# A change to a kernel

A Trainium2 kernel in raw Bass. Each change is traced through the code before it is run; then its result is given, and at the end why.

## The inputs

From the reference program:

~~~python
D_MODEL = 1024
BATCH = 1
SEQ = 512
DEPTH = 2
HEAD_DIM = 64
NSA_HEADS = 16
NSA_GROUPS = 2
NSA_HPG = NSA_HEADS // NSA_GROUPS
NSA_WIDTH = NSA_HEADS * HEAD_DIM
CMP_BLOCK = 32
CMP_STRIDE = 16
CMP_HIDDEN = 2 * HEAD_DIM
SEL_BLOCK = 64
SEL_TOPK = 8
WINDOW = 512
SEL_Q_BLOCK = 64
FOX_HEADS = 16
FOX_WIDTH = FOX_HEADS * HEAD_DIM
Q_BLOCK = 128
ROPE_THETA = 10000.0
RMS_EPS = 1e-6
NEG_INF = -1e30
FORCED_SCORE = 1e4
SPLITS = (
    NSA_WIDTH,
    3 * 2 * NSA_GROUPS * HEAD_DIM,
    3 * NSA_HEADS,
    NSA_WIDTH,
    FOX_WIDTH,
    FOX_WIDTH,
    FOX_WIDTH,
    FOX_HEADS,
    FOX_WIDTH,
    2 * D_MODEL,
)
IN_COLS = sum(SPLITS)
kernel_name = 'nsa_fox_gated_hybrid'
_drawn_inputs = setup_inputs
def setup_inputs(seed: int = 0) -> dict:
    key = jax.random.key(seed)
    ks = jax.random.split(key, 14)
    f32 = jnp.float32
    def nrm(k, shape, scale):
        return jax.random.normal(k, shape, f32) * scale
    return {
        'x': nrm(ks[0], (BATCH, SEQ, D_MODEL), 1.0),
        'norm_g': 1.0 + nrm(ks[1], (DEPTH, D_MODEL), 0.01),
        'w_in': nrm(ks[2], (DEPTH, D_MODEL, IN_COLS), D_MODEL ** -0.5),
        'b_forget': jax.random.uniform(ks[3], (DEPTH, FOX_HEADS), f32, 1.0, 5.0),
        'cmp_pe_k': nrm(ks[4], (DEPTH, CMP_BLOCK, HEAD_DIM), 0.1),
        'cmp_w1_k': nrm(ks[5], (DEPTH, CMP_BLOCK * HEAD_DIM, CMP_HIDDEN), (CMP_BLOCK * HEAD_DIM) ** -0.5),
        'cmp_w2_k': nrm(ks[6], (DEPTH, CMP_HIDDEN, HEAD_DIM), CMP_HIDDEN ** -0.5),
        'cmp_pe_v': nrm(ks[7], (DEPTH, CMP_BLOCK, HEAD_DIM), 0.1),
        'cmp_w1_v': nrm(ks[8], (DEPTH, CMP_BLOCK * HEAD_DIM, CMP_HIDDEN), (CMP_BLOCK * HEAD_DIM) ** -0.5),
        'cmp_w2_v': nrm(ks[9], (DEPTH, CMP_HIDDEN, HEAD_DIM), CMP_HIDDEN ** -0.5),
        'w_proj_nsa': nrm(ks[10], (DEPTH, NSA_WIDTH, D_MODEL), NSA_WIDTH ** -0.5),
        'w_proj_fox': nrm(ks[11], (DEPTH, FOX_WIDTH, D_MODEL), FOX_WIDTH ** -0.5),
        'w_out': nrm(ks[12], (DEPTH, D_MODEL, D_MODEL), D_MODEL ** -0.5),
        'final_g': 1.0 + nrm(ks[13], (D_MODEL,), 0.01),
    }
def setup_inputs(seed=0):
    import zlib
    import numpy as np
    out = dict(_drawn_inputs(seed))
    spreads = {}
    factors = {'norm_g': 8.0,
     'cmp_pe_k': 8.0,
     'cmp_w1_k': 2.826,
     'cmp_w2_k': 2.778,
     'cmp_pe_v': 4.951,
     'final_g': 5.485}
    for name, (base, spread) in spreads.items():
        noise = np.random.default_rng([zlib.crc32(name.encode()), seed]).standard_normal(out[name].shape)
        drawn = base * np.exp(spread * noise) if base else spread * noise
        out[name] = __import__('jax').numpy.asarray(drawn.astype(out[name].dtype))
    for name, factor in factors.items():
        out[name] = (out[name] * factor).astype(out[name].dtype)
    return out
~~~

## The kernel

This version passes the check below. Parts that the changes do not touch are left out, as marked.

~~~python
from contextlib import ExitStack
import numpy as np
import concourse.bass as bass
from concourse import mybir
F32 = mybir.dt.float32
F32R = mybir.dt.float32r
ALU = mybir.AluOpType
ACT = mybir.ActivationFunctionType
AX_X = mybir.AxisListType.X
P = 128
T = 512
D = 1024
DEPTH = 2
HD = 64
HEADS = 16
PAIRS = HEADS // 2
GROUPS = 2
KT = D // P
QT = T // P
CMP_BLOCK, CMP_STRIDE = 32, 16
N_CMP = (T - CMP_BLOCK) // CMP_STRIDE + 1
N_PAD = 32
GF = 4 * HEADS
CJ = CMP_BLOCK // 2
# ... lines 25 to 42 left out
U_CYCLE, U_MERGE, U_OUT, U_ALL = 10, 56, 88, 96
# ... lines 44 to 49 left out
GAINS, PLACES = (DEPTH + 1) * KT, 2 * DEPTH * CJ
# ... lines 51 to 63 left out
    def __init__(self, last=False):
        self.last = last
# ... lines 66 to 82 left out
        self.l, self.i, self.g, self.first, self.last = l, i, g, first, last
# ... lines 84 to 110 left out
def bass_trunk(nc, x, norm_g, w_in, b_forget, pe_k, w1_k, w2_k, pe_v, w1_v, w2_v, w_nsa, w_fox,
               w_out, final_g, rope_c, rope_s, out):
    ctx = ExitStack()
    with ctx:
# ... lines 115 to 121 left out
        u_hi = sb("u_hi", [P, KT, T], F32R)
# ... lines 123 to 131 left out
        ident = sb("ident", [P, P])
# ... lines 133 to 137 left out
        gains = sb("gains", [P, GAINS + PLACES])
        squared = sb("squared", [P, QT])
        rstd_t = sb("rstd_t", [P, QT])
        b_f = sb("b_f", [P, DEPTH])
# ... lines 142 to 170 left out
        with ExitStack() as own_place:
            scope.append(own_place)
            xT = sb("xT", [P, KT, T])
# ... lines 174 to 220 left out
        with ExitStack() as own:
# ... lines 222 to 225 left out
            x_nat = sb("x_nat", [P, QT, D])
            o_nat = sb("o_nat", [P, QT, D])
            o_t = sb("o_t", [P, 2, T])
            gain_rows = sb("gain_rows", [P, P])
            scope.pop()
        c_pe = gains[:, GAINS:GAINS + PLACES].rearrange("p (a l j) -> p a l j", a=2, l=DEPTH)
        gf_raw = o_t[:, 0, :].rearrange("p (k c) -> p k c", k=KT)
        x_dram = nc.dram_tensor("x_scratch", [P, KT, T], F32, kind="Internal").ap()
        f_dram = nc.dram_tensor("f_scratch", [HEADS, 2, T], F32R, kind="Internal").ap()
        acc = [psum(f"acc{n}", [P, T]) for n in range(2)]
        scores = [psum(f"scores{n}", [P, T]) for n in range(2)]
        turned = [psum(f"turned{n}", [P, T]) for n in range(2)]
# ... lines 238 to 243 stand in the diff
        kf_first = sem("kf_first")
        gains_landed = sem("gains_landed")
        places_landed = sem("places_landed")
        places_turned = sem("places_turned")
        places_done = sem("places_done")
        gains_turned = sem("gains_turned")
        gains_done = sem("gains_done")
        x_landed = [sem(f"x_landed{n}") for n in range(4)]
        x_turned = sem("x_turned")
        x_done = sem("x_done")
# ... lines 254 to 260 stand in the diff
        w_hi_done = sem("w_hi_done")
        w_lo_done = sem("w_lo_done")
        unit_mm = sem("unit_mm")
        sq_done = sem("sq_done")
        sq_added = sem("sq_added")
# ... lines 266 to 272 left out
        u_hi_done = sem("u_hi_done")
        u_lo_done = [sem("u_lo_even"), sem("u_lo_odd")]
# ... lines 275 to 286 left out
        c_raw_done = sem("c_raw_done")
# ... lines 288 to 360 left out
        def cycles(eng, l, body, unrolled=False):
# ... lines 362 to 371 left out
            body(Cycle(l, PAIRS - 1, 1, last=True))
# ... lines 373 to 380 left out
        def gain(n, k):
            return gains[:, KT * n + k:KT * n + k + 1]
# ... lines 383 to 386 left out
        def strided(pt, half, first, n):
            ap = pt[:, half, first:first + 384 * n] if first + 384 * n <= PT_COLS else None
            if ap is not None:
# ... lines 390 to 392 left out
        def turned_tiles(s, qt):
            bank = turned[s % 2][:, 0:P * (qt + 1)]
# ... lines 395 to 397 left out
        def _(sp):
            def load(src, l, col, width, half, par, free=None):
                sp.wait_ge(w_lo_done, 2 * half + par + 1 if free is None else free)
                apart(sp)
                sp.dma_start(w_raw[:, par:par + 1, :, 0:width],
                             src[:, bass.ds(l, 1), :, bass.ds(col, width)]).then_inc(w_landed[par], 16)
# ... lines 404 to 411 left out
            for n in range(4):
# ... lines 413 to 415 left out
                sp.dma_start(x_nat[:, :, cols], x[0].rearrange("(i p) d -> p i d", p=P)[:, :, cols]
                             ).then_inc(x_landed[n], 16)
            for l in range(DEPTH):
# ... lines 419 to 445 left out
                half, last = base + U_CYCLE // 2 + 3 * (PAIRS - 1), P * (PAIRS - 1)
                load(w_view, l, C_QB + last, P, half, 0)
                load(w_view, l, C_KB + last, P, half, 1)
                load(w_view, l, C_VB + last, P, half + 1, 0)
                load(w_view, l, C_ZB + last, P, half + 1, 1)
# ... lines 451 to 475 left out
        def _(pool):
            pool.memset(ident[:, :], 0.0).then_inc(consts, 1)
            pool.memset(ones[:, :], 1.0).then_inc(consts, 1)
            pool.wait_ge(consts, 2)
            pool.affine_select(out=ident[:, :], in_=ident[:, :], compare_op=ALU.not_equal, fill=1.0,
# ... lines 481 to 503 left out
            def rotate(l, n, src, to=q_rope):
# ... lines 505 to 510 left out
                pool.tensor_tensor(to[:, :], src[:, :], cosT[:, :], ALU.mult).then_inc(rope_parts, 1)
# ... lines 512 to 554 left out
            def scale_step(pair, s):
# ... lines 556 to 560 left out
                if branch is None:
# ... lines 562 to 566 left out
            def body(cycle):
# ... lines 568 to 576 left out
                at(CYCLE_STEPS + 1 if cycle.last else 16 + LAG_PV + 2, lambda: gate_output(cycle.nsa))
                if cycle.last:
                    at(CYCLE_STEPS + LAG_PV, lambda: gate_output(cycle.fox))
                else:
                    at(plan.end[2] + 4, lambda: q_sin(l * 10 + 3 + i))
                    at(plan.end[2] + 5, lambda: q_sum(l * 10 + 3 + i))
                for s in range(max([plan.slots] + [k + 1 for k in todo])):
                    if s < plan.slots and s - LAG_SCALE < CYCLE_STEPS and cycle.step(s - LAG_SCALE):
                        scale_step(*cycle.step(s - LAG_SCALE))
# ... lines 586 to 591 stand in the diff
                pool.dma_start(x_dram, xT[:, :, :]).then_inc(x_saved, 16)
                pool.wait_ge(x_saved, 16 * (l + 1))
                apart(pool)
                pool.memset(c_blk[:, :, :, :, N_CMP:N_PAD].rearrange("p a j g n -> p (a j g) n"),
                            0.0).then_inc(pads, 1)
# ... lines 597 to 619 left out
                pool.dma_start(xT[:, :, :], x_dram).then_inc(x_back, 16)
        @block.scalar
        def _(act):
            elsewhere = [0]
            def split_hi(half, par, width=P, wait=True):
                act.wait_ge(w_landed[par], 16 * (half + 1 - elsewhere[0]))
                if wait:
                    act.wait_ge(unit_mm, 2 * half + par - 1)
                act.activation(w_hi[:, par, :, 0:width], w_raw[:, par, :, 0:width],
                               ACT.Copy).then_inc(w_hi_done, 1)
            def square(n, k):
                act.wait_ge(x_done, X_DVE + KT * (n - 1) + k + 1)
# ... lines 632 to 639 stand in the diff
                act.wait_ge(var_done, n + 1)
                to = rstd_t if n == 0 else rstd
                act.activation(to[:, :], to[:, :], ACT.Sqrt).then_inc(std_done, 1)
            def swap_copy(c, places=range(4), c_prev=True, src=q_raw):
                if 0 in places:
# ... lines 645 to 647 left out
                for n in places:
                    to = 32 * (n ^ 1)
                    ins = act.activation(q_swap[to:to + 32, :], src[32 * n:32 * n + 32, :], ACT.Copy)
                if 3 in places:
                    ins.then_inc(swap_done, 1)
            def q_round(heads, waits, src=q_rope):
                for s, value in waits:
                    act.wait_ge(s, value)
                for h in heads:
                    ins = act.activation(q_nsa[own(h), h, :], src[own(h), :], ACT.Copy)
                if 1 in heads:
                    ins.then_inc(part_hi_done, 1)
            def qf_round(waits, heads=(0, 1)):
                for s, value in waits:
                    act.wait_ge(s, value)
                for h in heads:
                    ins = act.activation(q_fox[own(h), h, :, :],
                                         qk_raw[own(h), :].unsqueeze(1).broadcast_to([HD, 2, T]), ACT.Copy)
                if 1 in heads:
                    ins.then_inc(part_hi_done, 1)
            def kf_round(waits, heads=(0, 1)):
                for s, value in waits:
                    act.wait_ge(s, value)
                for h in heads:
                    for rows in (own(h), other(h)):
                        ins = act.activation(kf_hi[rows, h, :], qk_raw[own(h), :], ACT.Copy)
# ... lines 674 to 677 left out
            def k_round(src, places, waits):
                for s, value in waits:
                    act.wait_ge(s, value)
                for h, (b, stream) in enumerate(places):
                    for rows in (own(h), other(h)):
                        ins = act.activation(kk_hi[rows, b, stream, :], src[own(h), :], ACT.Copy)
                ins.then_inc(part_hi_done, 1)
            def v_round(n, to):
                act.wait_ge(v_turned, n + 1)
                act.activation(to, misc[:, :].rearrange("p (k s d) -> p s k d", k=QT, s=2),
                               ACT.Copy).then_inc(v_hi_done, 1)
            def z_tanh_of(r, b):
                act.wait_ge(z_raw_done, r + 2)
                act.wait_ge(z_done, r + 1)
                act.activation(z_th[:, :], z_silu[:, b, :], ACT.Tanh, scale=0.5).then_inc(z_th_done, 1)
            def gate_tanh(l, e, par):
                act.wait_ge(m_raw_done, 2 * (KT * l + e) + par + 1)
                act.activation(m_th[:, e % 2, par, :], m_th[:, e % 2, par, :], ACT.Tanh, scale=0.5)\
                    .then_inc(m_th_done, 1)
            def body(cycle):
# ... lines 698 to 701 left out
                for slot, units in plan.begin.items():
                    for u in units:
                        at(slot, lambda u=u: split_hi(*cycle.unit(u + 1)))
                qk = 2 * (l * PAIRS + i)
                if cycle.first or cycle.last:
# ... lines 707 to 710 left out
                if cycle.last:
# ... lines 712 to 716 left out
                if not cycle.last:
# ... lines 718 to 722 left out
                v, z = (2, 3) if cycle.last else (3, 4)
# ... lines 724 to 727 left out
                def exp_step(pair, s):
# ... lines 729 to 731 left out
                    act.activation(prob[:, ring, 0:width], prob[:, ring, 0:width], ACT.Exp,
                                   bias=row_max[:, ring:ring + 1], scale=-1.0,
                                   accum_out=row_sum[:, ring:ring + 1]).then_inc(s_exp, 1)
                def hi_step(pair, s):
# ... lines 736 to 739 left out
                    act.activation(pt_tiles(pt_hi, a, qt), turned_tiles(s, qt), ACT.Copy)\
                        .then_inc(pt_hi_done, 1)
                def lower_half(pair, h):
                    act.wait_ge(pv_mm, pair.a0 + pair.steps // QT // 2 * (h + 1))
                    act.activation(o_low[:, h, :], o_pair[HD:2 * HD, :], ACT.Copy, scale=0.5).then_inc(o_low_done, 1)
# ... lines 745 to 750 left out
                if cycle.last:
# ... lines 752 to 757 left out
                def cmp_exponent():
                    act.wait_ge(cmp_pool, 3 * m + 1)
                    act.activation(pc[:, :, :], pc[:, :, :], ACT.Exp, scale=SCALE).then_inc(cmp_exp, 1)
                def cmp_copy():
                    act.wait_ge(cmp_turned, m + 1)
                    act.activation(pc_t[0:2 * N_PAD, :], misc[0:2 * N_PAD, :], ACT.Copy).then_inc(cmp_pt_hi, 1)
                at(3, cmp_exponent)
                at(6, cmp_copy)
                for s in range(max([plan.slots] + [k + 1 for k in todo])):
                    if s < CYCLE_STEPS:
                        exp_step(*cycle.step(s))
                    if s < plan.slots and s - LAG_TURN < CYCLE_STEPS and cycle.step(s - LAG_TURN):
# ... lines 770 to 801 stand in the diff
                act.activation(gf_w[:, :, 0:GF], gf_raw[:, :, :], ACT.Copy).then_inc(w_hi_done, 2)
                elsewhere[0] += 1
            gf_high(0)
            for n in range(4):
                act.wait_ge(x_landed[n], 16)
            for qt in range(QT - 1):
                act.activation(o_nat[:, qt, :], x_nat[:, qt, :], ACT.Square,
                               accum_out=squared[:, qt:qt + 1]).then_inc(sq_summed, 1)
            for to, src in ((cosT[:, :], rope_c), (sinT[:, :], rope_s)):
                act.dma_start(to, src).then_inc(rope_landed, 16)
# ... lines 812 to 815 left out
            for l in range(DEPTH):
# ... lines 817 to 819 left out
                def compression_source(a):
                    act.wait_ge(c_raw_done, 2 * l + a + 1)
                    for g in range(GROUPS):
                        for par in range(2):
                            src = c_raw[own(g), a, :].rearrange("d (m a) -> d a m", a=2)
                            ins = act.activation(c_src[own(par), a, g, :], src[:, par, :], ACT.Copy)
                    ins.then_inc(c_src_done, 1)
                def compression_tanh(a):
                    act.wait_ge(c_hid_mm, 2 * l + a + 1)
                    act.activation(c_th[:, a, :], turned[a][:, 0:GROUPS * N_PAD], ACT.Tanh, scale=0.5)\
                        .then_inc(c_th_done, 1)
                if l:
                    split_hi(*kv(1))
# ... lines 833 to 835 left out
                split_hi(*kv(4), wait=False)
                act.wait_ge(unit_mm, 2 * half0 + 2)
                split_hi(*kv(5), wait=False)
                act.wait_ge(unit_mm, 2 * half0 + 4)
                act.activation(gf_low[:, :], o_pair[GF:P, :], ACT.Copy).then_inc(gf_low_done, 1)
# ... lines 841 to 843 left out
                act.activation(g_th[:, :], gf[0:3 * HEADS, :], ACT.Tanh, scale=0.5)\
                    .then_inc(g_th_done, 1)
                act.wait_ge(f_step, 6 * l + 2)
                act.activation(f_b[F_ROWS, :], f_b[F_ROWS, :], ACT.Exp, scale=-1.0).then_inc(f_exp, 1)
                split_hi(*kv(6))
# ... lines 849 to 851 left out
                split_hi(*kv(7))
# ... lines 853 to 857 left out
                act.activation(f_hi[F_ROWS, :], f_b[F_ROWS, :], ACT.Copy).then_inc(f_exp, 1)
                compression_tanh(1)
                swap_copy(l * 10 + 2, (0, 1), src=qk_raw)
                split_hi(*kv(8))
                swap_copy(l * 10 + 2, (2, 3), src=qk_raw)
                split_hi(*kv(9))
                k_round(q_rope, [(0, 1), (1, 1)], [(rope_done, l * 10 + 3)])
                split_hi(*kv(10))
# ... lines 866 to 870 left out
                def yt_high(mixer, pieces):
                    for k in pieces:
                        act.activation(yt_hi[mixer][:, k:k + 2, :], y_all[mixer][:, k:k + 2, :],
                                       ACT.Copy).then_inc(yt_hi_done, 1)
                def merged_high(e):
                    act.wait_ge(m_sum_done, KT * l + e + 1)
                    act.activation(m_hi[:, e:e + 1, :], m_sum[:, 0:1, :], ACT.Copy, scale=0.5)\
                        .then_inc(m_hi_done, 1)
                gate_tanh(l, 0, 1)
                split_hi(merge0 + 1, 1)
                act.wait_ge(y_mul, 2 * PAIRS * (l + 1) + 2)
                yt_high(0, (0, 2, 4, 6))
                split_hi(merge0 + 2, 0)
                gate_tanh(l, 1, 0)
                yt_high(1, (0, 2))
                split_hi(merge0 + 2, 1)
                gate_tanh(l, 1, 1)
                yt_high(1, (4, 6))
                split_hi(merge0 + 3, 0)
                merged_high(0)
                for e in range(2, KT):
                    half = merge0 + 2 * e - 1
                    split_hi(half, 1)
                    gate_tanh(l, e, 0)
                    split_hi(half + 1, 0)
                    gate_tanh(l, e, 1)
                    split_hi(half + 1, 1)
                    split_hi(half + 2, 0)
                    merged_high(e - 1)
                split_hi(merge0 + 2 * KT - 1, 1)
                split_hi(merge0 + 2 * KT, 0)
                merged_high(KT - 1)
                out0 = half0 + U_OUT // 2
                def normed(k):
                    square(l + 1, k)
                    if l + 1 < DEPTH:
                        u_high(l + 1, k)
# ... lines 908 to 910 left out
                    act.activation(o_t[:, k % 2, :], xT[:, k, :], ACT.Copy, scale=gain(DEPTH, k)).then_inc(o_t_done, 1)
                def landed_out(k):
                    act.wait_ge(o_turned, k + 1)
                    act.activation(o_nat[:, :, P * k:P * k + P], turned[k % 2][:, :].rearrange("p (q c) -> p q c", q=QT),
                                   ACT.Copy).then_inc(o_copied[k % 2], 1)
                for k in range(KT if l + 1 < DEPTH else KT - 2):
                    split_hi(out0 + (k + 1) // 2, (k + 1) % 2)
# ... lines 918 to 921 left out
                    if l + 1 == DEPTH and k > 2 and k % 2:
                        landed_out(k - 3)
                if l + 1 < DEPTH:
                    normed(KT - 1)
            def last_piece(h, p):
                cols = T_HALF[h]
                act.wait_ge(last_x, 2 * h + p + 1)
                act.wait_ge(sq_added, (KT - 1) * (DEPTH - 1) + KT - 4 + p)
                act.activation(squares[:, p, cols], xT[:, KT - 2 + p, cols], ACT.Square).then_inc(last_sq, 1)
                act.wait_ge(o_turned, KT - 3 + p)
                act.activation(o_t[:, p, cols], xT[:, KT - 2 + p, cols], ACT.Copy, scale=gain(DEPTH, KT - 2 + p)
                               ).then_inc(last_o_t, 1)
            def last_root(h):
                act.wait_ge(var_done, DEPTH + h + 1)
                act.activation(rstd_t[:, 2 * h:2 * h + 2], rstd_t[:, 2 * h:2 * h + 2], ACT.Sqrt).then_inc(std_done, 1)
            def last_scale(h):
                qt, bank = 2 * h + 1, (scores, turned)[h][1]
                act.wait_ge(rstd_t_done, DEPTH + h + 1)
# ... lines 940 to 960 left out
        def _(dve):
# ... lines 962 to 975 left out
            def u_low(n, k, src):
                dve.wait_ge(u_hi_done, KT * n + k + 1)
                dve.scalar_tensor_tensor(u_lo[:, k, :], src, gain(n, k), u_hi[:, k, :],
                                         ALU.mult, ALU.subtract).then_inc(u_lo_done[k % 2], 1)
            def variance(n):
                dve.wait_ge(sq_summed, QT - 1 + n)
                dve.wait_ge(row_squared, 2)
                to, src = (rstd_t, squared) if n == 0 else (rstd, misc)
                dve.tensor_scalar(to[:, :], src[:, :], 1.0 / D, EPS, ALU.mult, ALU.add).then_inc(var_done, 1)
# ... lines 985 to 995 left out
            def raw_of(half, par, c, waits, to=q_raw, bank=None):
# ... lines 997 to 999 left out
                scaled(to[:, :], acc[par][:, :] if bank is None else bank).then_inc(raw_done, 1)
# ... lines 1001 to 1037 left out
            def k_rest(src, places, parts):
                dve.wait_ge(part_hi_done, parts + 1)
                for h, (b, stream) in enumerate(places):
                    for rows in (own(h), other(h)):
                        ins = dve.tensor_tensor(kk_lo[rows, b, stream, :], src[own(h), :],
                                                kk_hi[own(h), b, stream, :], ALU.subtract)
                ins.then_inc(part_lo_done, 1)
            def v_rest(n, to, hi):
                dve.wait_ge(v_hi_done, n + 1)
                dve.tensor_tensor(to, misc[:, :].rearrange("p (k s d) -> p s k d", k=QT, s=2), hi,
# ... lines 1048 to 1052 left out
            def body(cycle):
# ... lines 1054 to 1070 left out
                at(plan.end[0] + (4 if cycle.first or cycle.last else 3), lambda: qf_rest(parts))
                if cycle.last:
# ... lines 1073 to 1076 left out
                if not cycle.last:
# ... lines 1078 to 1081 left out
                v, z = (2, 3) if cycle.last else (3, 4)
# ... lines 1083 to 1090 left out
                if cycle.last:
                    at(plan.end[4] + 1, lambda: gate_of(*cycle.unit(4)[:1], l, 0, 0))
                def max_step(pair, s):
# ... lines 1094 to 1099 left out
                    dve.tensor_tensor_reduce(prob[:, ring, 0:width], scores[s % 2][:, 0:width],
# ... lines 1101 to 1111 left out
                def head_output(pair, h):
                    dve.wait_ge(o_low_done, 2 * pair.r + h + 1)
                    y = y_all[0 if pair.nsa else 1][own(h), bass.ds(pair.i, 1), :]
                    dve.scalar_tensor_tensor(y, o_pair[0:HD, :].unsqueeze(1), 0.5, o_low[:, h:h + 1, :],
# ... lines 1116 to 1122 left out
                if cycle.last:
# ... lines 1124 to 1126 left out
                def cmp_top():
                    dve.wait_ge(cmp_s, m + 1)
                    flat = misc[:, 0:2 * QT * N_PAD].rearrange("p (a n) -> p a n", n=N_PAD)
# ... lines 1130 to 1138 left out
                def cmp_rest():
                    dve.wait_ge(cmp_pt_hi, m + 1)
                    dve.tensor_tensor(pc_t[2 * N_PAD:P, :], misc[0:2 * N_PAD, :], pc_t[0:2 * N_PAD, :],
                                      ALU.subtract).then_inc(cmp_pt_lo, 1)
                cv = o_pair[0:N_PAD, 0:GROUPS * HD].rearrange("n (g d) -> n g d", g=GROUPS)
# ... lines 1144 to 1175 left out
            dve.memset(row_inv[:, 0:1], 0.0).then_inc(w_lo_done, 2)
            dve.memset(row_inv[:, 1:2], 0.0).then_inc(z_done, 1)
            dve.memset(row_sum[:, 1:2], 0.0).then_inc(z_raw_done, 1)
            dve.memset(row_inv[:, 2:3], 0.0).then_inc(y_mul, 2)
            dve.memset(row_inv[:, 3:4], 0.0).then_inc(m_part, 2)
# ... lines 1181 to 1201 stand in the diff
            half0 = 0
            gf_lower()
            for n in range(4):
                dve.wait_ge(x_landed[n], 16)
            dve.tensor_tensor(o_nat[:, QT - 1, :], x_nat[:, QT - 1, :], x_nat[:, QT - 1, :], ALU.mult).then_inc(row_squared, 1)
# ... lines 1207 to 1212 stand in the diff
                    return half0 + n // 2, n % 2
                if l:
                    split_lo(*kv(1))
                    gf_lower()
                variance(l)
# ... lines 1218 to 1220 left out
                def c_raw_of(a):
                    half, par = kv(a)
                    dve.wait_ge(unit_mm, 2 * half + par + 1)
                    scaled(c_raw[:, a, :], acc[par][:, :]).then_inc(c_raw_done, 1)
                def blocks(a):
                    dve.wait_ge(c_src_done, 2 * l + a + 1)
                    dve.wait_ge(places_done, 1)
                    for n in range(CJ // 8):
                        src = c_src[:, a, :, :].rearrange("p g (m r) -> p r g m", r=8)[:, :, :, n:n + N_CMP]
                        pos = c_pe[:, a, l, 8 * n:8 * n + 8].unsqueeze(2).unsqueeze(3)
                        ins = dve.tensor_tensor(c_blk[:, a, 8 * n:8 * n + 8, :, 0:N_CMP], src,
                                                pos.broadcast_to([P, 8, GROUPS, N_CMP]), ALU.add)
                    ins.then_inc(c_blk_done, 1)
                def hidden(a):
                    dve.wait_ge(c_th_done, 2 * l + a + 1)
                    dve.scalar_tensor_tensor(c_hid[:, a, :], c_th[:, a, :], 1.0, turned[a][:, 0:GROUPS * N_PAD],
                                             ALU.add, ALU.mult).then_inc(c_hid_done, 1)
                split_lo(*kv(4))
                if l == 0:
                    dve.wait_ge(rstd_spread, 1)
                    dve.tensor_copy(rstd[:, :], misc[:, :]).then_inc(rstd_done, 1)
# ... lines 1242 to 1246 left out
                dve.tensor_tensor(gf[:, :], o_pair[0:GF, :], gf_low[:, :], ALU.add).then_inc(gf_sum_done, 1)
# ... lines 1248 to 1256 left out
                raw_of(*kv(4), l * 10, [(rope_done, l * 10)] if l else [], bank=scores[0][:, :])
# ... lines 1258 to 1272 left out
                dve.tensor_scalar(gates[:, :, :], misc[:, 0:QT * 3 * HEADS].rearrange("p (q c) -> p q c", q=QT),
# ... lines 1274 to 1290 left out
                ck = scores[0][0:HD, 0:GROUPS * N_PAD].rearrange("d (g n) -> d g n", g=GROUPS)
# ... lines 1292 to 1343 left out
                def residual(k):
                    dve.wait_ge(unit_mm, 2 * half0 + U_OUT + k + 1)
                    dve.tensor_tensor(xT[:, k, :], xT[:, k, :], acc[k % 2][:, :], ALU.add).then_inc(x_done, 1)
                def normed(k):
                    add_squares(l + 1, k)
                    if l + 1 < DEPTH:
                        u_low(l + 1, k, xT[:, k, :])
# ... lines 1351 to 1371 left out
            def last_add(h):
                cols = T_HALF[h]
                dve.wait_ge(last_sq, 2 * h + 1)
                dve.wait_ge(sq_added, (KT - 1) * (DEPTH - 1) + KT - 3)
# ... lines 1376 to 1381 left out
            def last_inverse(h):
                dve.wait_ge(std_done, DEPTH + h + 1)
                dve.reciprocal(rstd_t[:, 2 * h:2 * h + 2], rstd_t[:, 2 * h:2 * h + 2]).then_inc(rstd_t_done, 1)
            def last_scale(h):
                qt, bank = 2 * h, (scores, turned)[h][0]
                dve.wait_ge(rstd_t_done, DEPTH + h + 1)
# ... lines 1388 to 1411 left out
        def _(pe):
            def sum_squares(n):
                pe.wait_ge(sq_added, (KT - 1) * n)
                pe.matmul(misc[:, :], ones[:, :], sq_sum[:, :], start=True, stop=True).then_inc(sq_summed, 1)
# ... lines 1416 to 1420 left out
            def unit_piece(first, last, half, par, width=P, hi=None, lo=None, each_k=None, free=None, bank=None,
                           late_lo=False):
                for n in range(first, last):
# ... lines 1424 to 1430 left out
                    if n == 0:
                        if free is not None:
                            pe.wait_ge(*free)
                    if each_k is not None and which == 0:
                        pe.wait_ge(*each_k(k))
                    w = w_lo if which == 2 else w_hi
                    rhs = (lo if which == 1 else hi)[:, k, :] if hi is not None else \
                        (u_lo if which == 1 else u_hi)[:, k, :]
# ... lines 1439 to 1442 left out
            def bank_read(cycle, u):
# ... lines 1444 to 1451 left out
                if u == 4:
                    return (v_raw_done, l * 10 + 3 + i) if cycle.last else (raw_done, l * 10 + 4 + i)
                return (z_raw_done, r + 3) if cycle.last else (v_raw_done, l * 10 + 3 + i)
            def turn_v(n, src):
                pe.wait_ge(v_raw_done, n + 1)
                for kt in range(QT):
                    ins = pe.transpose(misc[:, P * kt:P * kt + P], src[:, P * kt:P * kt + P], ident[:, :])
                ins.then_inc(v_turned, 1)
            def body(cycle):
# ... lines 1461 to 1465 left out
                extra.setdefault(plan.end[2 if cycle.last else 3] + 2, []).append(turn)
                def score_step(pair, s):
# ... lines 1468 to 1475 left out
                    if not (cycle.first and pair is nsa and s < 2):
                        pe.wait_ge(s_max, pair.s0 + s - 1)
                    to = scores[s % 2][:, 0:n]
# ... lines 1479 to 1482 left out
                def turn_step(pair, s):
                    qt = s % QT
                    pe.wait_ge(s_scaled, pair.s0 + s + 1)
                    if not (cycle.first and pair is nsa and s < 2):
                        pe.wait_ge(pt_lo_done, pair.s0 + s - 1)
                    for kt in range(qt + 1):
                        ins = pe.transpose(turned[s % 2][:, P * kt:P * kt + P],
                                           prob[:, s % SM_RING, P * kt:P * kt + P], ident[:, :])
                    ins.then_inc(s_turned, 1)
                def value_step(pair, a):
                    h, stream, _ = pair.atts()[a]
                    per_head = pair.steps // QT // 2
                    first, last = a % per_head == 0, a % per_head == per_head - 1
# ... lines 1496 to 1498 left out
                    if cycle.first and pair is nsa and a == 0:
# ... lines 1500 to 1502 left out
                    for kt in range(QT):
                        q0 = P * kt
                        v = v_pair[:, pair.g, stream, kt, :] if pair.nsa else v_fox[:, stream, kt, :]
                        for m, pt in enumerate((pt_hi, pt_lo)):
                            ins = pe.matmul(o_pair[:, q0:T], v, pt[:, a % 2, 384 * kt + q0:384 * kt + T],
                                            start=first and (kt, m) == (0, 0),
                                            stop=last and (kt, m) == (QT - 1, 1))
                    ins.then_inc(pv_mm, 1)
                def cmp_scores():
# ... lines 1512 to 1515 left out
                    for qt in range(QT):
                        ins = pe.matmul(misc[:, 64 * qt:64 * qt + 64], q_raw[:, P * qt:P * qt + P],
                                        kcb[:, nsa.g, :], start=True, stop=True)
                    ins.then_inc(cmp_s, 1)
                def cmp_turn():
                    pe.wait_ge(cmp_pool, 3 * nsa.m + 3)
                    apart(pe)
                    for qt in range(QT):
                        ins = pe.transpose(misc[0:2 * N_PAD, P * qt:P * qt + P],
                                           pc[:, 2 * qt:2 * qt + 2, :].rearrange("p h n -> p (h n)"), ident[:, :])
                    ins.then_inc(cmp_turned, 1)
                def cmp_values(h):
                    if h == 0:
                        pe.wait_ge(cmp_pt_lo, nsa.m + 1)
                    pe.matmul(o_pair[:, :], vcb[:, nsa.g, h, :], pc_t[:, :], start=False, stop=False)
# ... lines 1531 to 1553 left out
            def run_in(n):
                for _ in range(n):
                    pe.matmul(x_banks[3][:, 0:P], ones[:, :], ones[:, :], start=True, stop=True)
            pe.wait_ge(consts, 3)
            def first_upper(k):
                pe.wait_ge(w_hi_done, 1)
                pe.wait_ge(u_lo_done[k % 2], k // 2 + 1)
                pe.matmul(acc[0][:, :], w_hi[:, 0, k, :], u_hi[:, k, :], start=(k == 0), stop=False)
                pe.matmul(acc[0][:, :], w_hi[:, 0, k, :], u_lo[:, k, :], start=False, stop=False)
# ... lines 1563 to 1600 stand in the diff
                def hidden(a):
                    pe.wait_ge(c_blk_done, 2 * l + a + 1)
                    for j in range(CJ):
                        ins = pe.matmul(turned[a][:, 0:GROUPS * N_PAD], c_w1[:, a, j, :],
                                        c_blk[:, a, j, :, :].rearrange("p g n -> p (g n)"),
                                        start=(j == 0), stop=(j == CJ - 1))
                    ins.then_inc(c_hid_mm, 1)
                if l:
# ... lines 1609 to 1614 stand in the diff
                    ins = pe.matmul(o_pair[:, :], gf_w[:, k, :], u_lo[:, k, :], start=False, stop=(k == KT - 1))
                ins.then_inc(unit_mm, 2)
                if l == 0:
                    spread_rstd(l)
                kv(4, bank=scores[0])
# ... lines 1620 to 1625 left out
                for i in range(QT):
                    ins = pe.transpose(misc[:, 48 * i:48 * i + 48], g_th[:, P * i:P * i + P],
                                       ident[0:3 * HEADS, 0:3 * HEADS])
# ... lines 1629 to 1635 left out
                pe.matmul(scores[0][0:HD, 0:64], c_w2[:, 0, :], c_hid[:, 0, :], start=True,
                          stop=True).then_inc(c_out_mm, 1)
                pe.wait_ge(c_hid_done, 2 * l + 2)
                for g in range(GROUPS):
                    ins = pe.matmul(o_pair[0:N_PAD, HD * g:HD * g + HD], c_hid[:, 1, N_PAD * g:N_PAD * g + N_PAD],
# ... lines 1641 to 1667 left out
                def turn_out(k):
# ... lines 1669 to 1671 left out
                    for i in range(QT):
                        ins = pe.transpose(turned[k % 2][:, P * i:P * i + P], o_t[:, k % 2, P * i:P * i + P], ident[:, :])
                    ins.then_inc(o_turned, 1)
                for k in range(KT if l + 1 < DEPTH else KT - 2):
                    unit_piece(0, 24, half0 + U_OUT // 2 + k // 2, k % 2, hi=m_hi, lo=m_lo,
                               each_k=(lambda n: (m_lo_done, KT * l + n + 1)) if k == 0 else None,
                               free=(m_part, 2 * KT * (l + 1) + 1 + k) if k < 2 else (x_done, X_DVE + KT * l + k - 1))
                    if l + 1 == DEPTH and k > 1:
                        turn_out(k - 2)
            def last_piece(h, p, first=0, last=24):
                half, cols = half0 + U_OUT // 2 + KT // 2 - 1, T_HALF[h]
                for n in range(first, last):
                    k, which = divmod(n, 3)
                    if n == 0 and h == 0:
                        pe.wait_ge(w_lo_done, 2 * half + p + 3)
                        pe.wait_ge(x_done, X_DVE + KT * (DEPTH - 1) + KT - 3 + p)
# ... lines 1688 to 1693 left out
            def last_sums(h):
                pe.wait_ge(last_added, h + 1)
                pe.wait_ge(var_done, DEPTH + h)
                for qt in (2 * h, 2 * h + 1):
                    pe.matmul(misc[:, qt:qt + 1], sq_sum[:, P * qt:P * qt + P], ones[:, 0:1],
                              start=(qt == 2 * h), stop=False, skip_group_check=True)
                pe.wait_ge(last_sq, 2 * h + 2)
                for qt in (2 * h, 2 * h + 1):
                    ins = pe.matmul(misc[:, qt:qt + 1], squares[:, 1, P * qt:P * qt + P], ones[:, 0:1],
                                    start=False, stop=(qt == 2 * h + 1), skip_group_check=True)
                ins.then_inc(last_summed, 1)
            def last_turns(h):
                pe.wait_ge(last_o_t, 2 * h + 2)
                for n in range(2):
                    qt, bank = 2 * h + n, (scores, turned)[h][n]
                    if h:
                        pe.wait_ge(o_copied[n], KT // 2 - 1)
                    for p in range(2):
                        ins = pe.transpose(bank[:, P * p:P * p + P], o_t[:, p, P * qt:P * qt + P], ident[:, :])
# ... lines 1713 to 1724 left out
_INS = ["x", "norm_g", "w_in", "b_forget", "cmp_pe_k", "cmp_w1_k", "cmp_w2_k", "cmp_pe_v", "cmp_w1_v",
        "cmp_w2_v", "w_proj_nsa", "w_proj_fox", "w_out", "final_g"]
# ... lines 1727 to 1748 left out
~~~

## The check

Each version is built for the chip and then run in the instruction-level simulator with its race detector on. The run must end, and the outputs must be finite and agree with the reference within bounds. A version can fail by a data race, a semaphore race, a deadlock, NaN or inf, wrong values, a read of memory that it has not written, or a refusal by the build. The simulator fills memory that was never written with NaN and refuses most reads of bytes that still belong to an earlier tile.

## Change 1, to the kernel above

~~~diff
--- before.py
+++ after.py
@@ -238,6 +238,7 @@
         o_pair = psum("o_pair", [P, T])
         misc = psum("misc", [P, T])
         x_banks = turned + scores
+        x_places = turned + scores + [o_pair, misc] + turned
         consts = sem("consts")
         consts_dma = sem("consts_dma")
         rope_landed = sem("rope_landed")
@@ -254,7 +255,7 @@
         x_odd = sem("x_odd")
         gf_landed = sem("gf_landed")
         row_squared = sem("row_squared")
-        X_DVE, X_ACT = KT // 2 - 1, KT // 2 + 1
+        X_DVE, X_ACT = KT // 2, KT // 2
         x_saved = sem("x_saved")
         x_back = sem("x_back")
         w_landed = [sem(f"w_landed{n}") for n in range(2)]
@@ -586,6 +587,8 @@
                     for what in todo.get(s, []):
                         what()
             for l in range(DEPTH):
+                if l == 0:
+                    pool.wait_ge(w_landed[0], 32)
                 pool.wait_ge(x_odd, X_ACT)
                 pool.wait_ge(x_done, X_DVE + KT * l)
                 apart(pool)
@@ -632,8 +635,8 @@
                 if k > 1:
                     act.wait_ge(sq_added, (KT - 1) * (n - 1) + k - 1)
                 act.activation(squares[:, k % 2, :], xT[:, k, :], ACT.Square).then_inc(sq_done, 1)
-            def u_high(n, k):
-                act.activation(u_hi[:, k, :], xT[:, k, :], ACT.Copy, scale=gain(n, k)).then_inc(u_hi_done, 1)
+            def u_high(n, k, src=None):
+                act.activation(u_hi[:, k, :], xT[:, k, :] if src is None else src, ACT.Copy, scale=gain(n, k)).then_inc(u_hi_done, 1)
             def table_of_sqrt():
                 act.activation(row_max[:, 0:1], ones[:, 0:1], ACT.Sqrt)
             def root(n):
@@ -770,32 +773,32 @@
                         hi_step(*cycle.step(s - LAG_TURN))
                     for what in todo.get(s, []):
                         what()
-            for n, src in ((0, norm_g[0]), (1, norm_g[1]), (DEPTH, final_g)):
-                act.dma_start(gain_rows[KT * n:KT * n + KT, :], src.rearrange("(k p) -> k p", p=P)
-                              ).then_inc(gains_landed, 16)
+            act.dma_start(gain_rows[0:KT * DEPTH, :], norm_g.rearrange("l (k p) -> (l k) p", p=P)).then_inc(gains_landed, 16)
+            act.dma_start(gain_rows[KT * DEPTH:GAINS, :], final_g.rearrange("(k p) -> k p", p=P)).then_inc(gains_landed, 16)
             for a, pe in ((0, pe_k), (1, pe_v)):
                 first = P - PLACES + a * DEPTH * CJ
                 act.dma_start(gain_rows[first:first + DEPTH * CJ, :], pe.rearrange("l (j a) d -> (l j) (a d)", a=2)
                               ).then_inc(places_landed, 16)
             act.wait_ge(consts, 2)
             table_of_sqrt()
-            for k in range(0, KT, 2):
-                last = k == KT - 2
-                for own_k in (k, k + 1) if last else (k + 1,):
-                    act.wait_ge(x_turned, own_k + 1)
-                    act.activation(xT[:, own_k, :], x_banks[own_k % 4][:, :], ACT.Copy).then_inc(x_odd, 1)
-                if k == 0:
-                    act.wait_ge(gains_done, 1)
-                if last:
-                    act.wait_ge(x_odd, X_ACT - 1)
-                else:
-                    act.wait_ge(x_done, k // 2 + 1)
-                u_high(0, k)
-                act.wait_ge(x_odd, X_ACT if last else k // 2 + 1)
-                u_high(0, k + 1)
-                if k == 0:
-                    split_hi(0, 0, wait=False)
+            def turned_high(k):
+                act.wait_ge(x_turned, k + 1)
+                u_high(0, k, x_places[k][:, :])
+            def turned_x(k):
+                act.wait_ge(u_lo_done[1], k // 2 + 1)
+                act.activation(xT[:, k, :], x_places[k][:, :], ACT.Copy).then_inc(x_odd, 1)
+            act.wait_ge(gains_done, 1)
+            turned_high(0)
+            split_hi(0, 0, wait=False)
+            turned_high(1)
+            turned_high(2)
+            turned_high(3)
+            turned_x(1)
+            for k in range(4, KT):
+                turned_high(k)
             split_hi(0, 1, wait=False)
+            for k in (5, 3, 7):
+                turned_x(k)
             def gf_high(l):
                 act.wait_ge(gf_landed, 32 * (l + 1))
                 act.wait_ge(gf_low_done, l)
@@ -1181,21 +1184,18 @@
             dve.memset(row_sum[:, 0:1], 0.0).then_inc(o_read, 1)
             def turned_x(k):
                 dve.wait_ge(x_turned, k + 1)
-                dve.tensor_copy(xT[:, k, :], x_banks[k % 4][:, :]).then_inc(x_done, 1)
-            turned_x(0)
+                dve.tensor_copy(xT[:, k, :], x_places[k][:, :]).then_inc(x_done, 1)
             dve.wait_ge(gains_turned, 1)
             dve.tensor_copy(gains[:, 0:GAINS], misc[:, 0:GAINS]).then_inc(gains_done, 1)
             dve.wait_ge(gains_done, 1)
-            u_low(0, 0, xT[:, 0, :])
-            u_low(0, 1, xT[:, 1, :])
-            turned_x(2)
+            turned_x(0)
+            u_low(0, 0, x_places[0][:, :])
             split_lo(0, 0)
-            turned_x(4)
-            for k in range(2, KT):
-                u_low(0, k, xT[:, k, :])
+            for k in range(1, KT):
+                u_low(0, k, x_places[k][:, :])
             split_lo(0, 1)
-            dve.wait_ge(places_turned, 1)
-            dve.tensor_copy(gains[:, GAINS:GAINS + PLACES], misc[:, GAINS:GAINS + PLACES]).then_inc(places_done, 1)
+            for k in (4, 2, 6):
+                turned_x(k)
             def gf_lower():
                 dve.wait_ge(w_hi_done, 2 * half0 + 4)
                 dve.tensor_tensor(gf_w[:, :, GF:P], gf_raw[:, :, :], gf_w[:, :, 0:GF], ALU.subtract).then_inc(w_lo_done, 2)
@@ -1207,6 +1207,8 @@
             dve.wait_ge(row_squared, 1)
             dve.tensor_reduce(squared[:, QT - 1:QT], o_nat[:, QT - 1:QT, :], AX_X, ALU.add).then_inc(row_squared, 1)
             dve.wait_ge(consts, N_CONSTS)
+            dve.wait_ge(places_turned, 1)
+            dve.tensor_copy(gains[:, GAINS:GAINS + PLACES], misc[:, GAINS:GAINS + PLACES]).then_inc(places_done, 1)
             for l in range(DEPTH):
                 half0 = l * (U_ALL // 2)
                 def kv(n):
@@ -1563,38 +1565,41 @@
             def first_lower(k):
                 pe.wait_ge(w_lo_done, 3)
                 return pe.matmul(acc[0][:, :], w_lo[:, 0, k, :], u_hi[:, k, :], start=False, stop=(k == KT - 1))
+            def turn_x(k):
+                pe.wait_ge(x_landed[k // 2], 16)
+                for i in range(QT):
+                    ins = pe.transpose(x_places[k][:, P * i:P * i + P], x_nat[:, i, P * k:P * k + P], ident[:, :])
+                ins.then_inc(x_turned, 1)
             run_in(8)
-            for k in range(KT):
-                pe.wait_ge(x_landed[k // 2], 16)
-                if k >= 4:
-                    pe.wait_ge(x_odd if k % 2 else x_done, k // 2 - 1)
-                for i in range(QT):
-                    ins = pe.transpose(x_banks[k % 4][:, P * i:P * i + P], x_nat[:, i, P * k:P * k + P], ident[:, :])
-                ins.then_inc(x_turned, 1)
-                if k == 0:
-                    pe.wait_ge(gains_landed, 16 * (DEPTH + 1))
-                    pe.transpose(misc[:, 0:GAINS], gain_rows[0:GAINS, :], ident[0:GAINS, 0:GAINS]
-                                 ).then_inc(gains_turned, 1)
-                if k == 1:
-                    run_in(3)
-                if k == 3:
-                    first_upper(0)
-                    first_upper(1)
-                if k == 5:
-                    first_lower(0)
-                    first_lower(1)
-            for k in range(2, KT):
+            turn_x(0)
+            pe.wait_ge(gains_landed, 32)
+            pe.transpose(misc[:, 0:GAINS], gain_rows[0:GAINS, :], ident[0:GAINS, 0:GAINS]).then_inc(gains_turned, 1)
+            turn_x(1)
+            run_in(3)
+            first_upper(0)
+            turn_x(2)
+            turn_x(3)
+            first_upper(1)
+            first_lower(0)
+            first_lower(1)
+            turn_x(4)
+            pe.wait_ge(gains_done, 1)
+            turn_x(5)
+            first_upper(2)
+            first_lower(2)
+            pe.wait_ge(x_done, 1)
+            turn_x(6)
+            pe.wait_ge(x_odd, 1)
+            turn_x(7)
+            for k in range(3, KT):
                 first_upper(k)
                 ins = first_lower(k)
             ins.then_inc(unit_mm, 1)
             pe.wait_ge(consts, N_CONSTS)
-            pe.wait_ge(places_landed, 32)
-            pe.transpose(misc[:, GAINS:GAINS + PLACES], gain_rows[P - PLACES:P, :], ident[P - PLACES:P, P - PLACES:P]
-                         ).then_inc(places_turned, 1)
             for l in range(DEPTH):
                 half0 = l * (U_ALL // 2)
-                readers = [(x_done, X_DVE + KT * l - 1), (x_done, X_DVE + KT * l), None, None,
-                           None, (c_raw_done, 2 * l + 2), (c_raw_done, 2 * l + 1),
+                readers = [(x_done, X_DVE + KT * l - 1) if l else None, (x_done, X_DVE + KT * l) if l else None, None, None,
+                           None if l else (x_done, X_DVE), (c_raw_done, 2 * l + 2), (c_raw_done, 2 * l + 1),
                            (raw_done, l * 10 + 2), (raw_done, l * 10 + 3), (v_raw_done, l * 10 + 1)]
                 def kv(n, **more):
                     unit_piece(0, 24, half0 + n // 2, n % 2, kv_widths[n], free=readers[n], **more)
@@ -1609,6 +1614,12 @@
                     kv(0, each_k=lambda k: (u_lo_done[k % 2], KT // 2 * l + k // 2 + 1))
                     sum_squares(l)
                 kv(1, late_lo=True)
+                if l == 0:
+                    pe.wait_ge(x_odd, 2)
+                    pe.wait_ge(places_landed, 32)
+                    pe.transpose(misc[:, GAINS:GAINS + PLACES], gain_rows[P - PLACES:P, :],
+                                 ident[P - PLACES:P, P - PLACES:P]).then_inc(places_turned, 1)
+                    pe.wait_ge(x_done, 2)
                 pe.wait_ge(w_lo_done, 2 * half0 + 2 + 4)
                 for k in range(KT):
                     pe.matmul(o_pair[:, :], gf_w[:, k, :], u_hi[:, k, :], start=(k == 0), stop=False)
~~~

### Trace

1. Hunks in order.
- `x_places`: eight places, turned0, turned1, scores0, scores1, o_pair, misc, turned0, turned1.
- `X_DVE, X_ACT` become 4 and 4 (were 3 and 5).
- Pool: at l=0 a wait on `w_landed[0]` for 32 before saving `xT`.
- `u_high` takes an optional source.
- ACT start: two gain DMAs instead of three; `u_hi` comes from PSUM; `xT` copies of 1, 5, 3, 7 come later.
- DVE start: copies 0, then 4, 2, 6; `u_low` reads PSUM; the `places` copy moves after the square reduction.
- PE start: `turn_x` is interleaved; `readers` change at l=0; the places transpose moves after `kv(1)`.

2. Gain loads. `norm_g.rearrange("l (k p) -> (l k) p", p=P)` gives 16 rows of 128, and `final_g` gives rows 16 to 23. Two DMAs of 16 meet `pe.wait_ge(gains_landed, 32)` only when both are complete. GAINS is 24, so `gain_rows[0:GAINS, :]` is written in full. This closes.

3. Counts. DVE increments `x_done` for 0, 4, 2, 6, which is 4. ACT increments `x_odd` for 1, 5, 3, 7, which is 4. Pool waits for both before `pool.dma_start(x_dram, xT...)`, so all eight slices are written. Later uses (`square`, `last_piece`, unit `free`) are symbolic in `X_DVE`, and at layer 0 the residual's first increment is the fifth. This closes.

4. Does the PE order deadlock? `turn_x(0)`, then the gains transpose; DVE copies and raises `gains_done`. ACT runs `turned_high(0)`, then `split_hi(0, 0)`. DVE copies place 0, runs `u_low(0,0)`, then `split_lo(0, 0)`, so `w_lo_done` reaches 2+1 = 3. PE `first_upper(0)` needs `w_hi_done` 1 and `u_lo_done[0]` 1: both come. `turn_x(1)` was issued earlier, so `turned_high(1)` and `u_low(0,1)` proceed, and `first_upper(1)` gets `u_lo_done[1]` 1. `first_lower` gets `w_lo_done` 3. `turn_x(6)` waits `x_done` 1 and `turn_x(7)` waits `x_odd` 1; neither producer depends on those turns. ACT `turned_high(6)` and `turned_high(7)` then proceed. The last passes, `first_upper(7)` and `first_lower(7)`, need `u_lo_done[1]` 4, which `u_low(0,7)` supplies. No cycle.

5. Is a bank rewritten while still being read? Turned0 is rewritten by `turn_x(6)`: its readers are `u_high(0)`, DVE `turned_x(0)` and `u_low(0,0)`. PE held `u_lo_done[0]` 1 in `first_upper(0)`, and `u_low` waited `u_hi_done` 1, so all three are covered. Turned1 is rewritten by `turn_x(7)`: `x_odd` 1 covers ACT's copy, and that copy waited `u_lo_done[1]` 1. Misc is rewritten by `turn_x(5)` only after `gains_done`. `run_in(3)` writes scores1 before `turn_x(3)`, in order on PE. This closes.

6. The later reuse. Places transpose into misc: `pe.wait_ge(x_odd, 2)` is met after ACT copies 1 and 5, and the copy of 5 waited `u_lo_done[1]` 3, so all misc readers are done. The first `o_pair` matmul follows `pe.wait_ge(x_done, 2)`, met after DVE copies 0 and 4. `kv(4, bank=scores[0])` waits `x_done` 4, which covers copy 2. `kv(1)` with no reader writes acc1, which no printed line has used before. `hidden(0)` follows DVE's own `blocks(0)`, which is behind copy 6. `hidden(1)` waits on a chain through ACT's `compression_source`, behind copy 7.

7. Can the moved places transpose block DVE? DVE runs `gf_lower()` before `dve.wait_ge(places_turned, 1)`. PE issues that transpose before `pe.wait_ge(w_lo_done, 6)`, needing only `kv(1)`, `x_odd` 2 and the DMAs. No cycle. `variance(0)` follows the copy on DVE, so the rstd chain comes after it. Waits inside `spread_rstd` are left out.

8. Pool's new wait. 32 on `w_landed[0]` means two loads into half 0 of `w_raw`. With the gate weights loaded elsewhere, the second belongs to unit 4 (`elsewhere[0] += 1`). The default load gate for half 2 is `w_lo_done` 5, which `gf_lower` supplies at 6 without Pool's save. The exact SP line is left out; no printed line makes a cycle.

9. Operands. `u_low` has one PSUM tensor (`x_places[k]`) and one SBUF tensor (`u_hi`), plus an SBUF scalar. The Trainium skill's PSUM page allows VectorE at most one PSUM tensor input. ACT reading PSUM with an SBUF scale is also legal.

10. Do ACT and DVE read one bank together? For every k from 1, `u_low(0, k)` waits `u_hi_done` k+1, so it follows ACT's `u_high`. ACT's copies wait `act.wait_ge(u_lo_done[1], k // 2 + 1)`, so they follow DVE's `u_low`. DVE's copies 4, 2, 6 follow all `u_low`. These pairs are ordered.

11. The case k=0 differs. DVE: `dve.wait_ge(gains_done, 1)`, then `turned_x(0)`, whose only wait is `x_turned` 1, then `tensor_copy(xT[:, 0, :], x_places[0])`. ACT: `act.wait_ge(gains_done, 1)`, then `turned_high(0)`, whose only wait is `x_turned` 1, then an activation reading `x_places[0]`. Both waits are met by the same two events. Nothing orders the two reads of turned0, over all 128 partitions and 512 columns.

12. Could some other event separate them? `x_done` 1 is not waited on by ACT before `turned_high(0)`, and `u_hi_done` is waited on by DVE only afterwards, in `u_low(0,0)`. Both engines are released at `gains_done` and read 512 columns for hundreds of nanoseconds, so overlap is nearly certain unless ACT is late from its DMA issue. The Trainium skill's PSUM page states that a ScalarE read and a VectorE read of one bank and quadrant at the same time is a collision, reads against reads included, and the readers get wrong data. The version before had no such pair: `u_high` read `xT`, and each place had one PSUM reader.

13. Weighing. Counts, operand rules, bank reuse and wait cycles all close on the printed lines. The one remaining fault is the unordered pair on turned0, `turned_x(0)` against `u_high(0)`. It is met at the first use of the new sources, and counts as a PSUM bank conflict. Should the detector take read pairs as harmless, the values would be right and the version would pass, since both only read. The forecast is a bank conflict, with real doubt on that point.

Verdict before the run: it fails with a data race (chance of passing: 47 in 100).

### Result

The version failed with a data race.

~~~text
PsumBankConflict: PSUM bank conflict (core 0): DVE READ(turned0) and the earlier Activation READ(turned0) both use PSUM bank 4, partitions 0-31, and nothing orders them: the earlier instruction is Activation instruction #6 and engine DVE is only synchronized with Activation instructions through #0.
Prior Instruction I-2249 : ACT Activation wait:S[x_turned]>=1 out=[dt.float32r@u_hi_set:[[4096, 128], [1, 512]]] in=[dt.float32@turned0_set:[[512, 128], [1, 512]], 0, dt.float32@gains_set:[[88, 128], [1, 1]], 0] func=ActivationFunctionType.Copy  update:S[u_hi_done]++1
Current Instruction I-5032 : DVE TensorCopy wait:S[x_turned]>=1 out=[dt.float32@xT_set:[[4096, 128], [1, 512]]] in=[dt.float32@turned0_set:[[512, 128], [1, 512]]]  update:S[x_done]++1
~~~

## Trying a fix

Step 11 found this fault: turned0 is PSUM bank 4, Activation instruction #6 is `u_high(0, 0)` and DVE's TensorCopy is `turned_x(0)`, synchronized only through #0. The copy needs `u_hi_done` 1 first; putting it behind `u_low(0, 0, ...)` supplies that wait, as for later places.

~~~diff
--- before.py
+++ after.py
@@ -1189,6 +1189,6 @@
             dve.tensor_copy(gains[:, 0:GAINS], misc[:, 0:GAINS]).then_inc(gains_done, 1)
             dve.wait_ge(gains_done, 1)
+            u_low(0, 0, x_places[0][:, :])
             turned_x(0)
-            u_low(0, 0, x_places[0][:, :])
             split_lo(0, 0)
             for k in range(1, KT):
~~~

`u_low(0, 0, ...)` waits for `u_hi_done` 1, so both DVE reads of turned0 follow ACT's read. ACT needs only `x_turned` 1 and `gains_done` 1 there, so no cycle arises. The count of `x_done` stays 4, and `turn_x(6)` still waits for the copy. The remaining risk is a fault hidden behind this one, such as a later bank reuse or Pool's wait on the left-out loads; the printed chains close, which favours a pass. Chance of passing: 83 in 100.

The patched version passed the check.

The pass confirms that `u_low(0, 0, ...)` ahead of `turned_x(0)` removes the reported conflict and that no further fault shows in the simulator; the patched version was not run on a chip. The patch cures the fault with the wait that `u_low` already had. It gives up the possible start of the copy before ACT's read completes; the rest of the change stays.

## Why change 1 failed

The rule is in the PSUM page of the Trainium skill: ScalarE and VectorE on one bank and quadrant at once collide, reads against reads included. Before the change each turned block had one PSUM reader, and `u_high` read `xT`. That page reports an execution error and mostly wrong data for colliding readers, so a run on the chip would go wrong if the two reads overlap; the overlap is not run.

The trace in hindsight. The forecast was right, though 47 in 100 left it close. Step 11 decided it, and step 10 had correctly ordered the pairs for every later k. Those two steps hold.

Step 12's "nearly certain" overlap is a guess about timing, not run. Steps 7 and 8 rested partly on left-out lines, of `spread_rstd` and of the load queue. The result settles step 13's doubt: the check does refuse an unordered pair of reads. The pass of the patched version bears out step 13's view that this pair was the one remaining fault.

To carry over. When a change makes a second engine read or write a PSUM bank and quadrant that another engine uses, check that semaphore waits, directly or through a chain, order the two accesses for every index, the first included. On trn2 two engines on one bank and quadrant at once collide, even when both only read.
